# A change to a kernel

A Trainium2 kernel in raw Bass. Each change is traced through the code before it is run; then its result is given, and at the end why.

## The inputs

From the reference program:

~~~python
D_MODEL = 1024
BATCH = 1
SEQ = 256
DEPTH = 2
HEAD_DIM = 64
MIX_WIDTH = D_MODEL
MOBA_HEADS = 6
MLSTM_HEADS = 4
SWA_Q_HEADS = 6
SWA_KV_HEADS = 2
MOBA_WIDTH = MOBA_HEADS * HEAD_DIM
MLSTM_WIDTH = MLSTM_HEADS * HEAD_DIM
SWA_Q_WIDTH = SWA_Q_HEADS * HEAD_DIM
SWA_KV_WIDTH = SWA_KV_HEADS * HEAD_DIM
MOBA_BLOCK = 256
MOBA_TOPK = 3
MOBA_Q_CHUNK = 64
MLSTM_CHUNK = 64
CONV_WIDTH = 4
SWA_WINDOW = 128
ROPE_THETA = 10000.0
D_FF = 4 * D_MODEL
NORM_EPS = 1e-6
IN_SPLITS = (MOBA_WIDTH, MOBA_WIDTH, MOBA_WIDTH, SWA_Q_WIDTH, SWA_KV_WIDTH, SWA_KV_WIDTH, 2 * MLSTM_WIDTH, MLSTM_WIDTH, MLSTM_WIDTH, MLSTM_HEADS, MLSTM_HEADS)
IN_WIDTH = sum(IN_SPLITS)
GRID_W = 64
CTX_LEN = 256
N_Q_HEADS = 8
N_KV_HEADS = 2
GQA_GROUP = N_Q_HEADS // N_KV_HEADS
ATTN_WIDTH = N_Q_HEADS * HEAD_DIM
KV_WIDTH = N_KV_HEADS * HEAD_DIM
CONV_GROUPS = 4
CONV_WIDTH_2 = CONV_GROUPS * 64
CONV_K = 3
FOURIER_GROUPS = 4
FOURIER_GROUP_DIM = 64
N_BRANCHES = 3
D_FF_2 = 4 * D_MODEL
Q_BLOCK = 128
def setup_inputs(seed=0):
    out = dict(first_inputs(seed))
    for name, value in second_inputs(seed + 1).items():
        if name != "x":
            out[name + "_2"] = value
    return out
def setup_inputs(seed=0):
    import zlib
    import numpy as np
    out = dict(_drawn_inputs(seed))
    spreads = {}
    factors = {'conv_b': 4.109,
     'igate_b': 41.654,
     'mlstm_norm': 4.577,
     'moba_q_norm': 8.0,
     'moba_k_norm': 8.0,
     'swa_q_norm': 8.0,
     'swa_k_norm': 8.0,
     'swa_sinks': 3.645,
     'ctx_2': 8.0,
     'c_ctx_2': 3.045,
     'b_mod_2': 4.688,
     'g_norm1_2': 4.441,
     'g_norm2_2': 3.526,
     'g_q_2': 8.0,
     'g_k_2': 8.0}
    for name, (base, spread) in spreads.items():
        noise = np.random.default_rng([zlib.crc32(name.encode()), seed]).standard_normal(out[name].shape)
        drawn = base * np.exp(spread * noise) if base else spread * noise
        out[name] = __import__('jax').numpy.asarray(drawn.astype(out[name].dtype))
    for name, factor in factors.items():
        out[name] = (out[name] * factor).astype(out[name].dtype)
    return out
~~~

## The kernel

This version passes the check below. Parts that the changes do not touch are left out, as marked.

~~~python
from contextlib import ExitStack
import numpy as np
import concourse.bass as bass
from concourse import mybir
F32 = mybir.dt.float32
F32R = mybir.dt.float32r
ALU = mybir.AluOpType
ACT = mybir.ActivationFunctionType
AX_X = mybir.AxisListType.X
P = 128
D = 1024
KT = D // P
S = 256
# ... lines 14 to 34 left out
RAW_N, HL_N = 3, 4
# ... lines 36 to 53 left out
class Layer:
    def __init__(self, l):
        c = LAYERS[-1].end if l else 0
        self.m_in = Slot(c, l > 0)
# ... lines 58 to 60 left out
        self.m_mlp = Slot(self.c_o + 4, True)
        self.c_mlp = self.m_mlp.next
# ... lines 63 to 66 left out
class Pass:
    def __init__(self, p):
        self.p, self.layer, self.stream = p, (0, 0, 1)[p], (1, 0, 0)[p]
        mini = p == 2
        self.mini = mini
        self.c = (PASSES[-1].end if p else LAYERS[-1].end) + mini
        self.m_in = Slot(self.c, p != 1)
        self.c_in = self.m_in.next
        self.m_o = Slot(self.c_in + 23, True)
        self.c_o = self.m_o.next
        self.m_mlp = Slot(self.c_o + 4, not mini)
        self.c_mlp = self.m_mlp.next
        self.end = self.c_mlp + 32
        self.g = GR1 * DEPTH + GR2 * p + mini
        self.u = UC1 * DEPTH + UC2 * p
        self.t = 12 * DEPTH + 14 * p + 4 * mini
        self.src = 3 * DEPTH + 4 * p + mini
        self.norm = 2 * DEPTH + 2 * p + mini
        self.pow = 5 * DEPTH + 3 * p + 2 * mini
        self.mlp = DEPTH + p
        self.qk = p + mini
        self.att = 16 * p
# ... lines 89 to 94 left out
NO_SLOT = Slot(0, False)
# ... lines 96 to 98 left out
        self.src, self.t, self.norm, self.pow = ((q.src - 1, q.t - 4, q.norm - 1, q.pow - 2) if mini else
                                                 (q.src, q.t, q.norm, q.pow))
# ... lines 101 to 103 left out
K_M = 384
# ... lines 105 to 107 left out
K_BD = K_CL + 4 * S
K_W = K_BD + 256
# ... lines 110 to 144 left out
def build(nc, a, out):
    with ExitStack() as ctx:
# ... lines 147 to 158 left out
        X = sb("X", [P, NT, D])
        at_ah = at[0]
        AH = sb("AH", [P, KT, S], F32R)
        AL = sb("AL", [P, KT, S], F32R)
        at_yn = at[0]
        YN = sb("YN", [P, NT, D])
# ... lines 165 to 173 left out
        CT = sb("CT", [P, K_W])
# ... lines 175 to 183 left out
        SEL = sb("SEL", [4, 2])
# ... lines 185 to 230 left out
        YA = sb("YA", [P, NT, 512], F32, at_yn + 4096)
        UB = sb("UB", [P, 3, 2, S], F32, at_pm)
        TM = sb("TM", [P, 2, 512], F32, at_pt)
# ... lines 234 to 236 left out
        CTX = sb("CTX", [P, NT, D])
# ... lines 238 to 244 left out
        YC = sb("YC", [P, 2, S])
        YF = sb("YF", [P, 2, S])
# ... lines 247 to 251 left out
        PS = ctx.enter_context(nc.psum_tensor("PS", [P, 8, 512], F32))
        s_cst = sem("constants_loaded")
        s_row = sem("parameter_rows_loaded")
# ... lines 255 to 257 left out
        s_lo = sem("chunk_split_done")
        s_used = sem("chunk_used")
        s_gfree = sem("group_evacuated")
        s_ufree = sem("ubank_evacuated")
        s_mrow = sem("mod_rows_copied")
        s_mcol = sem("mod_columns")
# ... lines 264 to 279 left out
        s_sq = sem("qk_squares")
# ... lines 281 to 332 left out
        s_fyc = sem("fourier_branch")
        s_yc = sem("conv_branch")
        s_yh = sem("branches_high")
        s_yl = sem("branches_low")
# ... lines 337 to 342 left out
        s_oe2 = sem("head2_output_copied")
# ... lines 344 to 381 left out
        def chunks2(q):
# ... lines 383 to 399 left out
            yield from mod_chunks(q.m_mlp)
# ... lines 401 to 405 left out
        def scaled_by(e):
            return norm_scale(e.q, 0, e.stream)
# ... lines 408 to 421 stand in the diff
                for k, (src, kt, n) in enumerate(chunks1(l)):
                    c = LAYERS[l].m_in.c + k
                    load(c, src, kt, n)
                    if c == LAYERS[-1].c_mlp:
                        sp.wait_ge(s_src, 3 * l + 2)
                        sp.dma_start(CTX[:, :, :], a["ctx_2"][0].rearrange("(t p) d -> p t d", p=P)).then_inc(s_ctx, 16)
            for q in PASSES:
                for k, (src, kt, n) in enumerate(chunks2(q)):
                    c = q.c - q.mini + k
                    load(c, src, kt, n)
            sp.wait_ge(s_out, 32)
# ... lines 433 to 453 left out
        def _(act):
            def cast(dst, src):
                return nc.scalar.copy(dst, src)
# ... lines 457 to 461 left out
            n_cst, n_row = [0], [0]
            def const(dst, src):
                act.dma_start(dst, src).then_inc(s_cst, 16)
                n_cst[0] += 1
# ... lines 466 to 473 stand in the diff
            const(PR0[72:80, :], a["c_ctx_2"].rearrange("(k p) -> k p", p=P))
            const(PR0[80:112, :], a["conv_w"].rearrange("l j (k p) -> (l j k) p", p=P))
# ... lines 476 to 481 stand in the diff
            rows(IFB[:, :, 0:4], a["igate_b"])
            rows(IFB[:, :, 4:8], a["fgate_b"])
# ... lines 484 to 486 left out
            assert n_cst[0] == N_CONST and n_row[0] == N_ROWS
            def parameters():
                act.wait_ge(s_par, 1)
                cast(PAR[:, 0:120], PS[:, 6, 0:120])
                cast(PAR[:, 128:236], PS[:, 7, 0:108]).then_inc(s_parc, 1)
                act.wait_ge(s_parc, 1)
            def silu_c():
                nc.scalar.activation(SGC[:, :], PAR[:, 64:80], ACT.Sigmoid).then_inc(s_cs, 1)
                act.wait_ge(s_cs, 2)
                cast(C4[:, :, 0:2], CS[:, :, :].rearrange("p s k -> p k s")).then_inc(s_c4, 1)
            def split(c):
                act.wait_ge(s_raw[c % RAW_N], 16 * (c // RAW_N + 1))
                act.wait_ge(s_used, c + 1)
                n = chunk_words(c)
                cast(HI[:, c % HL_N, 0:n], RAW[:, c % RAW_N, 0:n]).then_inc(s_hi, 1)
# ... lines 502 to 508 left out
            def high(n, scale=None, shift=None, steps=range(4)):
                for s in steps:
                    act.wait_ge(s_tp, n + s - steps[0] + 1)
                    dst = AH[:, 2 * s:2 * s + 2, :].rearrange("p a n -> p (a n)")
                    if scale is None:
                        cast(dst, PS[:, 6 + s % 2, :]).then_inc(s_thi, 1)
# ... lines 515 to 524 left out
                    else:
                        link(last)
                        cast(dst, TMP[:, s % 2, :]).then_inc(s_thi, 1)
            def copy_group(pair, c, dst, n):
                act.wait_ge(s_used, c + 1 + HL_N)
                for t in range(NT):
                    last = cast(dst[:, t, :], PS[:, 2 * pair + t, 0:n])
                last.then_inc(s_gfree, 1)
# ... lines 533 to 535 left out
            def rows_out(m, banks):
                if m.here:
                    for j in range(2):
                        act.wait_ge(s_used, m.c + 2 * j + 2 + HL_N)
                        cast(ROWS[0:4, j, :], PS[0:4, banks[j], :]).then_inc(s_mrow, 1)
                    ahead(m.c + 2)
                    ahead(m.c + 3)
            def mlp(q, c, u):
                e = EARLY.get(q)
                for i in range(4):
                    for j in range(8):
# ... lines 547 to 555 left out
                        if j < 4:
                            act.wait_ge(s_used, c + 8 * i + j + 1 + HL_N)
# ... lines 558 to 561 left out
            for l in range(DEPTH):
                L = LAYERS[l]
                c0, g0, u0, t0, h0 = L.c_in, GR1 * l, UC1 * l, 3 * l, 12 * l
# ... lines 565 to 567 left out
                else:
                    act.wait_ge(s_gfree, g0 + 2)
# ... lines 570 to 580 left out
                for k in range(12):
# ... lines 582 to 584 left out
                    if k in (1, 2):
                        act.wait_ge(s_used, c0 + k + 1 + HL_N)
# ... lines 587 to 596 left out
                    if k == 6:
                        act.wait_ge(s_gfree, g0 + 5)
# ... lines 599 to 607 left out
                    if k == 9:
                        copy_group(0, c0 + k, Z[:, :, 1536:1792], 256)
                        act.wait_ge(s_gfree, g0 + 7)
                        nc.scalar.activation(QK[:, :, 12:NQK, :].rearrange("p t h d -> p t (h d)"),
                                             Z[:, :, C_SQ:C_SV], ACT.Square).then_inc(s_sq, 1)
                    if k == 11:
                        copy_group(1, c0 + k, Z[:, :, Z_LV:Z_GATE], 512)
                        act.wait_ge(s_gfree, g0 + 8)
# ... lines 616 to 624 left out
                def weights_turned(j):
                    act.wait_ge(s_mt, 3 * l + j + 1)
                    cast(PTM[:, j, :, :].rearrange("p a n -> p (a n)"), PS[:, 6 + MT_BANK[j], :]).then_inc(s_mtc, 1)
# ... lines 628 to 640 left out
                for h in range(14):
# ... lines 642 to 650 left out
                    if h == 4:
                        act.wait_ge(s_qk, 2 * l + 2)
                        cast(QK[:, :, NQK, :], QK[:, :, NQK - 1, :])
                        cast(QK[:, :, NQK + 1, :], QK[:, :, NQK - 2, :]).then_inc(s_qsw, 1)
# ... lines 655 to 671 left out
                act.wait_ge(s_gfree, g0 + 8 + 2)
# ... lines 673 to 682 left out
            def gate_rows(n, banks):
                act.wait_ge(s_gt, n + 1)
                cast(GTB[:, 0:512], PS[:, banks[0], :])
                cast(GTB[:, 512:1024], PS[:, banks[1], :]).then_inc(s_gtc, 1)
            for q in PASSES:
                c0, g0, R = q.c_in, q.g, CTX if q.stream else X
                if q.p == 0:
                    act.wait_ge(s_scl, 1)
                if q.mini:
                    ahead(q.c - 1)
                    act.wait_ge(s_gfree, q.g - 1 + 2)
                    sum_squares(X)
                    copy_group(0, q.c - 1, ZN[:, :, N_K:1024], 256)
                    act.wait_ge(s_gfree, q.g + 2)
# ... lines 697 to 699 left out
                    spare(q.m_in, 0)
                elif q.p == 0:
                    spare(q.m_in, 0)
                    act.wait_ge(s_gfree, q.g + 2)
                    sum_squares(R)
                if q.p != 1:
                    spare(q.m_in, 1)
                    high(q.t, *norm_scale(q, 0, q.stream))
                if q.mini:
                    act.wait_ge(s_qk2, q.qk)
                    cast(QK2[:, :, 10, :], QK2[:, :, 9, :])
                    cast(QK2[:, :, 11, :], QK2[:, :, 8, :]).then_inc(s_qw2, 1)
                rows_out(q.m_in, (0, 2))
# ... lines 713 to 718 stand in the diff
                        act.wait_ge(s_used, c0 + k + 1 + HL_N)
                        cast(UB[:, k, :, :].rearrange("p a n -> p (a n)"), PS[:, 4 + (q.u + k) % 2, :]).then_inc(s_ufree, 1)
                    if k == 0 and q.mini:
                        keys_out(q.qk - 1, 3 * (q.qk - 1), 1)
                    if k == 3:
                        copy_group(0, c0 + k, ZN[:, :, N_F:N_Q], 256)
                    if k == 5:
                        copy_group(1, c0 + k, ZN[:, :, N_Q:N_K], 512)
                    if k == 6:
                        copy_group(0, c0 + k, ZN[:, :, N_K:1024], 256)
                        act.wait_ge(s_gfree, g0 + 3 + 2)
# ... lines 730 to 733 left out
                        for j in range(2):
                            last = cast(A12[:, j, :, :].rearrange("p a n -> p (a n)"), PS[:, 6 + j, :])
                        last.then_inc(s_fac, 1)
                    if k == 7:
                        act.wait_ge(s_fy, q.p + 1)
                        cast(YF[:, :, :].rearrange("p a n -> p (a n)"), PS[:, 6, :]).then_inc(s_fyc, 1)
                    if k >= 8 and k % 2 == 0:
                        j = k // 2 - 4
                        act.wait_ge(s_used, c0 + k + 1 + HL_N)
# ... lines 743 to 749 stand in the diff
                        for j in range(2):
                            act.wait_ge(s_qt2, qt0 + j + 1)
                            cast(QT2[:, 2 * j:2 * j + 2, :].rearrange("p a n -> p (a n)"),
                                 PS[:, 6 + j, :]).then_inc(s_qc2, 1)
                        keys_out(q.qk, qt0 + 2, q.stream)
                    for v in units(k):
                        if v < 16:
                            h, t = divmod(v, 2)
                            n = 256 if q.stream else 512
                            act.wait_ge(s_n2, q.att + v + 1)
                            act.wait_ge(s_t2, q.att + v + 1)
                            nc.scalar.activation(PM[:, v % 2, 0:n], PS[:, 4 + v % 2, 0:n], ACT.Exp,
                                                 bias=NM2[:, h, t:t + 1], accum_out=SM2[:, h, t:t + 1]).then_inc(s_e2, 1)
                        if v >= 4:
# ... lines 764 to 774 stand in the diff
                        high(q.t + 4, steps=(2, 3))
                spare(q.m_o, 0)
                spare(q.m_o, 1)
                high(q.t + 6)
                gate_rows(2 * q.p, (2, 3))
                rows_out(q.m_o, (4, 5))
                for k in range(4):
                    ahead(q.c_o + k)
                spare(q.m_mlp, 0)
                act.wait_ge(s_gfree, g0 + 17 + 2)
# ... lines 785 to 791 left out
            for half in range(2):
                act.wait_ge(s_gfree, LP.g + GR2 - 1 + half + 2)
# ... lines 794 to 797 left out
        def _(dve):
# ... lines 799 to 803 left out
            tt, ts, stt = nc.vector.tensor_tensor, nc.vector.tensor_scalar, nc.vector.scalar_tensor_tensor
# ... lines 805 to 807 left out
            def split(c):
                dve.wait_ge(s_hi, c + 1)
                n = chunk_words(c)
                tt(LO[:, c % HL_N, 0:n], RAW[:, c % RAW_N, 0:n], HI[:, c % HL_N, 0:n].bitcast(F32),
                   ALU.subtract).then_inc(s_lo, 1)
# ... lines 813 to 815 left out
            def norm(n, m, src):
                dve.wait_ge(s_ss, n + 1)
                ts(MS[:, 0:2], SSQ[:, :], 1.0 / D, EPS, ALU.mult, ALU.add).then_inc(s_ms, 1)
# ... lines 819 to 822 left out
            def low(n, scale=None, shift=None, steps=range(4)):
                for s in steps:
# ... lines 825 to 827 left out
                    dve.wait_ge(s_thi, n + s - steps[0] + 1)
# ... lines 829 to 839 left out
                    else:
                        tt(lo, full, hi, ALU.subtract).then_inc(s_tlo, 1)
            def add_group(c, half, res=X, gate=None, g=None):
                dve.wait_ge(s_used, c + 1 + HL_N)
                cols = slice(512 * half, 512 * half + 512)
                src = [PS[:, 2 * half + t, :] for t in range(NT)]
                if gate is not None:
                    dve.wait_ge(s_gfree, g + 2)
# ... lines 848 to 850 left out
                    src = [TM[:, t, :] for t in range(NT)]
                for t in range(NT):
                    last = tt(res[:, t, cols], src[t], res[:, t, cols], ALU.add)
                last.then_inc(s_gfree, 1)
# ... lines 855 to 858 left out
            def mod_out(m, banks):
                if m.here:
                    for j in range(2):
                        g = m.g + j
                        l, k = g // 12, 4 * (g % 12)
                        dve.wait_ge(s_mcol, g + 1)
                        tt(MOD[:, l, k:k + 4, :], PS[:, banks[j], 0:8].rearrange("p (c s) -> p c s", s=2),
                           PAR[:, 128 + 48 * l + k:132 + 48 * l + k].unsqueeze(2).to_broadcast((P, 4, 2)),
                           ALU.add).then_inc(s_modc, 1)
# ... lines 868 to 875 left out
            def mlp(q, c, u, m):
                e = EARLY.get(q)
                for i in range(4):
                    for j in range(8):
# ... lines 880 to 888 left out
                        if j < 4:
# ... lines 890 to 896 left out
                            tt(HIDL[:, j // 2, cols:cols + 2, :].rearrange("p a n -> p (a n)"),
                               U2[:, j % 2, :], hid.bitcast(F32), ALU.subtract).then_inc(s_hl, 1)
# ... lines 899 to 905 left out
            dve.wait_ge(s_row, 16 * N_ROWS)
# ... lines 907 to 910 left out
            tt(C4[:, :, 2:4], CS[:, :, :].rearrange("p s k -> p k s"), C4[:, :, 0:2].bitcast(F32),
               ALU.subtract).then_inc(s_c4, 1)
            for l in range(DEPTH):
                L = LAYERS[l]
                c0, g0, u0, t0, h0 = L.c_in, GR1 * l, UC1 * l, 3 * l, 12 * l
# ... lines 916 to 926 left out
                def qk_squares(r):
                    q, z, n, _ = parts(r)
                    dve.wait_ge(s_sq, 2 * l + r + 1)
                    link(nc.vector.tensor_reduce(MS[:, 0:2 * n].rearrange("p (t h) -> p t h", t=NT), q, AX_X, ALU.add))
                    ts(MS[:, 0:2 * n], MS[:, 0:2 * n], 1.0 / DH, EPS, ALU.mult, ALU.add).then_inc(s_ms, 1)
                def qk_norm(r):
                    q, z, n, gains = parts(r)
                    dve.wait_ge(s_rs, 5 * l + 2 + r)
                    rs = RS[:, 0:2 * n].rearrange("p (t h) -> p t h", t=NT).unsqueeze(3)
                    link(tt(q, z, rs.to_broadcast((P, NT, n, DH)), ALU.mult))
                    for i, (h1, h2) in enumerate(gains):
                        qh = QK[:, :, h1:h2, :]
                        g = GN[:, l:l + 1, 2 * r + i:2 * r + i + 1, :].to_broadcast((P, NT, h2 - h1, DH))
                        last = tt(qh, qh, g, ALU.mult)
                    link(last)
                def qk_sin(r):
                    q, z, n, _ = parts(r)
                    sin = CT[:, K_R1 + 64:K_R1 + 128].rearrange("p (t h d) -> p t h d", t=NT, h=1)
                    b = sin.to_broadcast((P, NT, n, 32))
                    tt(z[:, :, :, 0:32], q[:, :, :, 32:64], b, ALU.mult)
                    link(tt(z[:, :, :, 32:64], q[:, :, :, 0:32], b, ALU.mult))
# ... lines 948 to 954 left out
                def convolve(*js):
                    wc = lambda j, q: PAR[:, 80 + 16 * l + 4 * j + q:81 + 16 * l + 4 * j + q]
                    for j in js:
                        for q in range(4):
                            if j == 0:
                                last = ts(CV[:, q, :], XP[:, q, 0:S], wc(0, q), PAR[:, 112 + 4 * l + q:113 + 4 * l + q],
                                          ALU.mult, ALU.add)
                            else:
                                last = stt(CV[:, q, :], XP[:, q, j:j + S], wc(j, q), CV[:, q, :], ALU.mult, ALU.add)
                        last.then_inc(s_cv, 1) if j == 3 else link(last)
                zero_m, caus = CT[:, K_M:K_M + 128], CT[:, K_M + 128:K_M + 256]
                f = G8[:, :, 4:8]
                for k in range(12):
                    ahead(c0 + k)
                    if k == 1:
                        dve.wait_ge(s_gfree, g0 + 3)
                        link(tt(G8[:, :, :], Z[:, :, Z_GATE:ZW], IFB[:, l:l + 1, :].to_broadcast((P, NT, 8)), ALU.add))
                        stt(GT1[:, :, :], f, -1.0, f, ALU.mult, ALU.min).then_inc(s_ga, 1)
                        mod_out(L.m_in, (2, 3))
                    if k == 2:
                        dve.wait_ge(s_gl, l + 1)
                        stt(GT2[:, :, :], f, 0.0, GT1[:, :, :], ALU.min, ALU.subtract).then_inc(s_lf, 1)
                    if k == 3:
                        dve.wait_ge(s_b, l + 1)
                        link(nc.vector.tensor_copy(BS[:, :, :], PS[:, 6, 0:8].rearrange("p (t h) -> p t h", t=NT)))
                        link(tt(ES[:, :, :], G8[:, :, 0:4], BS[:, :, :], ALU.subtract))
                        for t in range(NT):
# ... lines 982 to 990 stand in the diff
                            m = (zero_m if j == 1 else caus).unsqueeze(1).to_broadcast((P, ML_H, P))
                            last = tt(ME[:, j, :, :], PS[:, 6 + j // 2, :].rearrange("p (h n) -> p h n", h=ML_H), m,
# ... lines 993 to 995 left out
                    if k == 6:
                        link(tt(RMX[:, 1, :], RMX[:, 1, :], RMX[:, 2, :], ALU.max))
                        link(ts(RR[:, :, :], RMX[:, 0:2, :], 0.0, None, ALU.max))
                        for j in range(3):
                            last = tt(ME[:, j, :, :], ME[:, j, :, :],
# ... lines 1001 to 1017 stand in the diff
                for j in range(3):
                    for b in range(2):
# ... lines 1020 to 1024 left out
                def divide(col, h1):
                    link(nc.vector.reciprocal(RIN[:, h1:h1 + 6, :], SUM[:, h1:h1 + 6, :]))
                    y = YN[:, :, col:col + 6 * DH].rearrange("p t (h d) -> p t h d", h=6)
# ... lines 1028 to 1030 left out
                for h in range(13):
                    if h < 12:
# ... lines 1033 to 1040 left out
                        if h < MOBA_H:
                            ts(NB[:, h, :], MX[:, h % 2, :], -ISC, None, ALU.mult).then_inc(s_nb, 1)
# ... lines 1043 to 1070 left out
                    if h == 9:
# ... lines 1072 to 1075 left out
                        ts(MS[:, 0:8], MS[:, 0:8], 1.0 / DH, EPS, ALU.mult, ALU.add).then_inc(s_ms, 1)
# ... lines 1077 to 1113 left out
            def head_squares(q, n, h1):
# ... lines 1115 to 1118 left out
                ts(MS[:, 0:w], MS[:, 0:w], 1.0 / DH, EPS, ALU.mult, ALU.add).then_inc(s_ms, 1)
# ... lines 1120 to 1136 left out
            for q in PASSES:
                c0, g0, R = q.c_in, q.g, CTX if q.stream else X
                if q.mini:
# ... lines 1140 to 1144 left out
                    spare(q.m_in, 1)
                    low(q.t, *norm_scale(q, 0, q.stream))
                    spare(q.m_in, 2, 3)
                if q.p == 0:
                    spare(q.m_in, 0)
                    norm(q.norm, q.pow, R)
                    spare(q.m_in, 1)
                    low(q.t, *norm_scale(q, 0, q.stream))
                    spare(q.m_in, 2, 3)
                for k in range(19):
                    ahead(c0 + k)
                    if k == 0:
# ... lines 1157 to 1162 stand in the diff
                        wc = lambda j, b: PAR[:, 224 + 6 * q.layer + 2 * j + b:225 + 6 * q.layer + 2 * j + b]
                        for b in range(2):
                            last = ts(YC[:, b, :], CXP[:, b, 0:S], wc(0, b), None, ALU.mult)
                        link(last)
                    if k in (4, 5):
                        for b in range(2):
                            last = stt(YC[:, b, :], CXP[:, b, k - 3:k - 3 + S], wc(k - 3, b), YC[:, b, :], ALU.mult,
                                       ALU.add)
                        link(last)
                        if k == 5:
                            tt(YC[:, :, :], YC[:, :, :], UB[:, 0, :, :], ALU.mult).then_inc(s_yc, 1)
# ... lines 1174 to 1176 left out
                    if k == 8 and q.stream == 0:
# ... lines 1178 to 1186 left out
                        tt(qk[:, :, :, 0:32], qk[:, :, :, 0:32], z[:, :, :, 0:32], ALU.subtract)
                        tt(qk[:, :, :, 32:64], qk[:, :, :, 32:64], z[:, :, :, 32:64], ALU.add).then_inc(s_qk2, 1)
                    for v in units(k):
                        n = 256 if q.stream else 512
                        if v < 16:
                            h, t = divmod(v, 2)
                            dve.wait_ge(s_s2, q.att + v + 1)
                            nc.vector.tensor_reduce(NM2[:, h, t:t + 1], PS[:, 4 + v % 2, 0:n], AX_X, ALU.max,
                                                    negate=True).then_inc(s_n2, 1)
                        if 2 <= v < 18:
# ... lines 1197 to 1205 stand in the diff
                    y = YA[:, t, :].rearrange("p (h d) -> p h d", h=QH)
                    last = tt(y, y, RN2[:, :, t].unsqueeze(2).to_broadcast((P, QH, DH)), ALU.mult)
                last.then_inc(s_src, 1)
                for k in range(19, 23):
                    b, halfs = ((0, (0, 1)), (1, (0, 1)), (2, (0,)), (2, (1,)))[k - 19]
                    ahead(c0 + k)
                    for half in halfs:
                        if b < 2 and half == 0:
                            dve.wait_ge(s_bg, 2 * q.p + b + 1)
                        else:
                            dve.wait_ge(s_used, c0 + k + 1 + HL_N)
# ... lines 1217 to 1221 left out
                        last.then_inc(s_gfree, 1)
                        if b > 0:
                            dve.wait_ge(s_gfree, g0 + 9 + 2 * b + half + 1 + 2)
# ... lines 1225 to 1232 left out
                dve.wait_ge(s_src, q.src + 3)
# ... lines 1234 to 1246 left out
                dve.wait_ge(s_gfree, g0 + 17 + 2)
# ... lines 1248 to 1250 left out
                spare(q.m_mlp, 2, 3)
                mlp(q.mlp, q.c_mlp, q.u + 3, q.m_mlp)
                dve.wait_ge(s_gtc, 2 * q.p + 2)
                for half in range(2):
                    add_group(q.c_mlp + 30 + half, half, R, GTB, g0 + 17 + half)
        @block.tensor
        def _(pe):
            mm = nc.tensor.matmul
            pe.wait_ge(s_cst, 16 * N_CONST)
# ... lines 1260 to 1268 stand in the diff
                    if m.here and s == 2:
                        mod_chunk(m, 3, banks)
                    pe.wait_ge(s_tlo, n + s + 1)
                    for k in range(2):
                        for t in range(NT):
                            col = 128 * (2 * (s + first) + k)
                            last = nc.tensor.transpose(PS[:, 6 + (s + first) % 2, 256 * k + 128 * t:256 * k + 128 * t + 128],
                                                       src[:, t, col:col + 128], IDM)
                    last.then_inc(s_tp, 1)
                return n
# ... lines 1279 to 1287 left out
            def tokens_out(c, k, bank, kt, n, ah, al, first, last, ts=None, tile=0):
# ... lines 1289 to 1299 left out
                ins.then_inc(s_used, 1)
            def features_out(c, k, bank, ah, al, ts=None):
# ... lines 1302 to 1312 left out
                ins.then_inc(s_used, 1)
            def group(g, c, k, n=512):
                pe.wait_ge(s_gfree, g + 1)
# ... lines 1316 to 1320 left out
            def mod_chunk(m, j, banks):
# ... lines 1322 to 1327 left out
                last.then_inc(s_used, 1)
            def mod_columns(m, banks):
                if m.here:
                    for j in range(2):
                        pe.wait_ge(s_mrow, m.g + j + 1)
                        for k in range(4):
                            last = mm(PS[:, banks[j], 2 * k:2 * k + 2], ROWS[0:4, j, 128 * k:128 * k + 128], SEL[:, :],
                                      start=True, stop=True)
                        last.then_inc(s_mcol, 1)
# ... lines 1337 to 1359 left out
            for l in range(DEPTH):
                L = LAYERS[l]
                c0, g0, u0, t0, h0 = L.c_in, GR1 * l, UC1 * l, 3 * l, 12 * l
                pe.wait_ge(s_ufree, u0 + 2)
                pe.wait_ge(s_gfree, g0 + 2)
                ts = transposes(t0, 4 * t0, YN, m=L.m_in, banks=(2, 3))
# ... lines 1366 to 1372 left out
                for k in range(3, 12):
                    g = g0 + (k - 1) // 2 if k < 10 else g0 + 5
                    pe.wait_ge(s_gfree, g + 1)
# ... lines 1376 to 1391 left out
                pe.wait_ge(s_gfree, g0 + 5 + 2)
# ... lines 1393 to 1418 left out
                pe.wait_ge(s_gfree, g0 + 6 + 2)
# ... lines 1420 to 1480 left out
                ts = transposes(t0 + 1, 4 * t0 + 4, YN, m=L.m_o)
                pe.wait_ge(s_gfree, g0 + 6 + 1)
                half_group(L.c_o, L.c_o, 0, 0, ts=ts)
                mod_columns(L.m_o, (4, 5))
# ... lines 1485 to 1492 stand in the diff
                    pe.wait_ge(s_qc2, n + j + (2 if len(steps) == 1 or j == 2 else 1))
                    for k in range(2):
# ... lines 1495 to 1499 left out
            def gate_rows(n, banks):
                pe.wait_ge(s_dgb, n + 1)
                for j in range(2):
                    last = mm(PS[:, banks[j], :], ONES, DGB[:, 4 * j:4 * j + 4, :].rearrange("p k n -> p (k n)"),
                              start=True, stop=True)
                last.then_inc(s_gt, 1)
            for q in PASSES:
                c0, g0 = q.c_in, q.g
                qt0 = 3 * q.p + (1 if q.mini else 0)
                if q.mini:
                    pe.wait_ge(s_gfree, g0 - 1 + 1)
# ... lines 1511 to 1518 stand in the diff
                    if k == 0 and q.mini:
                        pe.wait_ge(s_qw2, q.qk)
                        turn_heads(qt0 - 1, ((8, 6),))
                    if k == 0:
                        mod_columns(q.m_in, (0, 2))
                    if k == 1:
                        mod_done(q.m_in)
                pe.wait_ge(s_gfree, g0 + 1)
                tokens_out(c0 + 3, c0 + 3, 0, KT, 256, AH, AL, True, True)
                pe.wait_ge(s_gfree, g0 + 2)
                for h in range(2):
                    half_group(c0 + 4 + h, c0 + 4 + h, 1, h)
                pe.wait_ge(s_gfree, g0 + 3)
                tokens_out(c0 + 6, c0 + 6, 0, KT, 256, AH, AL, True, True)
                for f in range(2):
                    for b in range(2):
                        for t in range(NT):
                            tab = CT[:, K_CL + 2 * S * f + S * t:K_CL + 2 * S * f + S * t + S]
# ... lines 1537 to 1539 left out
                for k in range(7, 19):
                    if k % 2:
                        pe.wait_ge(s_gfree, g0 + 3 + (k - 7) // 2 + 2)
                    half_group(c0 + k, c0 + k, 0, (k - 7) % 2)
                    if k == 7:
                        pe.wait_ge(s_fac, q.p + 1)
                        for b in range(2):
                            for f in range(2):
# ... lines 1548 to 1554 stand in the diff
                        pe.wait_ge(s_qc2, qt0 + 3 + 2)
                    n = 256 if q.stream else 512
                    for v in units(k):
                        if v < 16:
                            h, t = divmod(v, 2)
                            r = 64 * (h % 2)
                            pe.wait_ge(s_e2, q.att + v + 1)
# ... lines 1562 to 1564 left out
                        if 2 <= v < 18:
                            pe.wait_ge(s_e2, q.att + v - 2 + 1 + 2)
                            pe.wait_ge(s_p2, q.att + v - 2 + 1)
# ... lines 1568 to 1571 left out
                        if v >= 4:
                            h, t = divmod(v - 4, 2)
                            pe.wait_ge(s_p2, q.att + v - 4 + 1 + 2)
                            pe.wait_ge(s_oe2, q.att + v - 4 + 1)
                            for j in range(n // 128):
                                last = mm(PS[:, 2 + v % 2, 0:DH], PTS[:, v % 2, 128 * j:128 * j + 128],
                                          VB[:, j + 2 * q.stream, DH * (h // 4):DH * (h // 4) + DH],
# ... lines 1579 to 1590 stand in the diff
                                o, cols = PS[:, 2 * half + t, :], slice(512 * half, 512 * half + 512)
                                th, tl = (w[:, 2 * b + j, 128 * t:128 * t + 128] for w in (AH, AL))
                                mm(o, th, hi[:, j, cols], start=j == 0, stop=False)
                                mm(o, th, lo[:, j, cols], start=False, stop=False)
                                last = mm(o, tl, hi[:, j, cols], start=False, stop=j == 1)
                        last.then_inc(s_used if half else s_bg, 1)
                    if b == 0:
                        ts = transposes(q.src + 1, q.t + 4, YA, (2, 3))
                tile_split(ts, 2)
                for half in range(2):
                    pe.wait_ge(s_gfree, g0 + 13 + half + 1)
                    c = c0 + 21 + half
                    tokens_out(c, c, 2 * half, 4, 512, AH[:, 4:8, :], AL[:, 4:8, :], True, True)
                ts = transposes(q.src + 2, q.t + 6, M2, m=q.m_o)
                pe.wait_ge(s_gfree, g0 + 15 + 2)
                gate_rows(2 * q.p, (2, 3))
                for half in range(2):
                    if half == 1:
                        pe.wait_ge(s_gtc, 2 * q.p + 1)
                    pe.wait_ge(s_gfree, g0 + 15 + half + 1)
                    for h in range(2):
                        half_group(q.c_o + 2 * half + h, q.c_o + 2 * half + h, half, h, ts=None if half else ts)
# ... lines 1613 to 1623 stand in the diff
          "w_four_out_2", "w_attn_out_2", "w_o_2", "w_ff1_2", "w_ff2_2"]
def kernel(**inputs):
    import concourse.bacc as bacc
# ... lines 1627 to 1629 left out
    for name in INPUTS:
        v = np.ascontiguousarray(inputs[name])
        arrays[f"in_{name}"] = v
        args[name] = nc.dram_tensor(f"in_{name}", v.shape, mybir.dt.from_np(v.dtype), kind="ExternalInput").ap()
    table = shape_constants()
    arrays["constants"] = table
    args["constants"] = nc.dram_tensor("constants", table.shape, F32, kind="ExternalInput").ap()
    pairs = np.tile(np.eye(2, dtype=np.float32), (2, 1))
    arrays["selector"] = pairs
    args["selector"] = nc.dram_tensor("selector", pairs.shape, F32, kind="ExternalInput").ap()
# ... lines 1640 to 1642 left out
~~~

## The check

Each version is built for the chip and then run in the instruction-level simulator with its race detector on. The run must end, and the outputs must be finite and agree with the reference within bounds. A version can fail by a data race, a semaphore race, a deadlock, NaN or inf, wrong values, a read of memory that it has not written, or a refusal by the build. The simulator fills memory that was never written with NaN and refuses most reads of bytes that still belong to an earlier tile.

## Change 1, to the kernel above

~~~diff
--- before.py
+++ after.py
@@ -408,14 +408,17 @@
         def norm_scale(q, n, stream):
             return (lambda k: SCL[:, q.layer, n, k, stream:stream + 1],
                     lambda k: MOD[:, q.layer, M_SH[n] + k, stream:stream + 1])
+        UNITS = (0, 3, 6, 9, 11, 13, 15, 17, 20)
         def units(k):
-            return range(2 * (k - 10), 2 * (k - 10) + (4 if k == 18 else 2)) if k >= 10 else ()
+            return range(*UNITS[k - 11:k - 9]) if k >= 11 else ()
         block = ctx.enter_context(nc.Block())
         @block.sync
         def _(sp):
             sp.dma_start(X[:, :, :], a["x"][0].rearrange("(t p) d -> p t d", p=P)).then_inc(s_xin, 16)
             def load(c, src, kt, n):
                 sp.wait_ge(s_lo, c + 1)
+                if c == 1:
+                    sp.wait_ge(s_cst, 16 * N_CONST)
                 dst = RAW[:, c % RAW_N, 0:kt * n].rearrange("p (a n) -> p a n", a=kt)
                 sp.dma_start(dst, src).then_inc(s_raw[c % RAW_N], 16)
             for l in range(DEPTH):
@@ -466,8 +469,7 @@
             def rows(dst, src):
                 act.dma_start(dst, src.partition_broadcast(P)).then_inc(s_row, 16)
                 n_row[0] += 1
-            const(CT[:, :], a["constants"])
-            const(SEL[:, :], a["selector"])
+            const(CT[:, 0:K_M], a["constants"][:, 0:K_M])
             for name, row, n in (("ln1", 0, 16), ("ln2", 16, 16), ("g_norm1_2", 32, 16), ("g_norm2_2", 48, 16)):
                 const(PR0[row:row + n, :], a[name].rearrange("l (k p) -> (l k) p", p=P))
             const(PR0[64:72, :], a["c_2"].rearrange("l (k p) -> (l k) p", p=P))
@@ -476,6 +478,9 @@
             const(PR0[112:120, :], a["conv_b"].rearrange("l (k p) -> (l k) p", p=P))
             const(PR1[0:96, :], a["b_mod_2"].rearrange("l (k p) -> (l k) p", p=P))
             const(PR1[96:108, :], a["w_conv_2"].rearrange("l j (k p) -> (l j k) p", p=P))
+            const(SEL[:, :], a["selector"])
+            act.dma_start(CT[:, K_M:K_W], a["constants"][:, K_M:K_W]).then_inc(s_row, 16)
+            n_row[0] += 1
             for i, name in enumerate(("moba_q_norm", "moba_k_norm", "swa_q_norm", "swa_k_norm")):
                 rows(GN[:, :, i, :], a[name])
             rows(MN[:, :, :], a["mlstm_norm"].rearrange("l h d -> l (h d)"))
@@ -713,6 +718,12 @@
                 qt0 = 3 * q.p + (1 if q.mini else 0)
                 for k in range(19):
                     ahead(c0 + k)
+                    if k == 18:
+                        act.wait_ge(s_yc, q.p + 1)
+                        act.wait_ge(s_fyc, q.p + 1)
+                        act.wait_ge(s_used, c0 + 18 + HL_N)
+                        cast(AH[:, 0:2, :], YC[:, :, :])
+                        cast(AH[:, 2:4, :], YF[:, :, :]).then_inc(s_yh, 1)
                     if k == 0 and q.p == 1:
                         act.wait_ge(s_gfree, q.g + 2)
                     if k < 3:
@@ -743,7 +754,7 @@
                         for t in range(NT):
                             last = nc.scalar.activation(GA[:, t, 512 * j:512 * j + 512], PS[:, t, :], ACT.Tanh, scale=0.5)
                         last.then_inc(s_gfree, 1)
-                    if k == 9:
+                    if k == 10:
                         act.wait_ge(s_qk2, q.qk + 1)
                         cast(QK2[:, :, 10, :], QK2[:, :, 9, :])
                         cast(QK2[:, :, 11, :], QK2[:, :, 8, :]).then_inc(s_qw2, 1)
@@ -764,11 +775,6 @@
                             h, t = divmod(v - 4, 2)
                             act.wait_ge(s_o2, q.att + v - 4 + 1 + 2)
                             cast(YA[:, t, DH * h:DH * h + DH], PS[:, 2 + v % 2, 0:DH]).then_inc(s_oe2, 1)
-                act.wait_ge(s_yc, q.p + 1)
-                act.wait_ge(s_fyc, q.p + 1)
-                act.wait_ge(s_used, c0 + 19 + HL_N)
-                cast(AH[:, 0:2, :], YC[:, :, :])
-                cast(AH[:, 2:4, :], YF[:, :, :]).then_inc(s_yh, 1)
                 for k in range(19, 23):
                     ahead(c0 + k)
                     if k == 19:
@@ -982,9 +988,10 @@
                             last = tt(DG[:, t, :, :], IDM.unsqueeze(1).to_broadcast((P, ML_H, P)),
                                       ES[:, t, :].unsqueeze(2).to_broadcast((P, ML_H, P)), ALU.mult)
                         last.then_inc(s_dg, 1)
-                    if k == 4:
                         dve.wait_ge(s_ufree, u0 + 2 + 2)
                         convolve(0)
+                    if k == 4:
+                        convolve(1)
                     if k == 5:
                         dve.wait_ge(s_eb, l + 1)
                         for j in range(3):
@@ -1001,17 +1008,17 @@
                                       RR[:, (j + 1) // 2, :].unsqueeze(2).to_broadcast((P, ML_H, P)), ALU.subtract)
                         last.then_inc(s_me, 1)
                         tt(GT2[:, :, :], BS[:, :, :], RR[:, :, :], ALU.add).then_inc(s_mem, 1)
-                        convolve(1)
+                        convolve(2)
                     if k == 7:
-                        convolve(2, 3)
+                        convolve(3)
+                        qk_squares(0)
                     if k == 8:
-                        qk_squares(0)
+                        qk_norm(0)
+                    if k == 9:
+                        qk_sin(0)
                         dve.wait_ge(s_sg, l + 1)
                         tt(CV[:, :, :], CV[:, :, :], SG[:, :, :], ALU.mult).then_inc(s_lqk, 1)
-                    if k == 9:
-                        qk_norm(0)
                     if k == 10:
-                        qk_sin(0)
                         qk_cos(0)
                 dve.wait_ge(s_mex, l + 1)
                 dve.wait_ge(s_ms3, l + 1)
@@ -1157,6 +1164,10 @@
                         mod_out(q.m_in, (0, 2))
                         if q.mini:
                             norm_scales(1, 1)
+                    if k == 18:
+                        dve.wait_ge(s_yh, q.p + 1)
+                        tt(AL[:, 0:2, :], YC[:, :, :], AH[:, 0:2, :].bitcast(F32), ALU.subtract)
+                        tt(AL[:, 2:4, :], YF[:, :, :], AH[:, 2:4, :].bitcast(F32), ALU.subtract).then_inc(s_yl, 1)
                     if k == 3:
                         dve.wait_ge(s_ufree, q.u + 3 + 2)
                         link(tt(CXP[:, :, 1:1 + S], UB[:, 1, :, :], UB[:, 2, :, :], ALU.mult))
@@ -1197,9 +1208,6 @@
                             dve.wait_ge(s_t2, q.att + v - 2 + 1 + 2)
                             dve.wait_ge(s_o2, q.att + v - 2 + 1)
                             nc.vector.tensor_copy(PTS[:, v % 2, 0:n], PS[:, 6 + v % 2, 0:n]).then_inc(s_p2, 1)
-                dve.wait_ge(s_yh, q.p + 1)
-                tt(AL[:, 0:2, :], YC[:, :, :], AH[:, 0:2, :].bitcast(F32), ALU.subtract)
-                tt(AL[:, 2:4, :], YF[:, :, :], AH[:, 2:4, :].bitcast(F32), ALU.subtract).then_inc(s_yl, 1)
                 dve.wait_ge(s_oe2, q.att + 16 + 2)
                 link(nc.vector.reciprocal(RN2[:, :, :], SM2[:, :, :]))
                 for t in range(NT):
@@ -1260,9 +1268,11 @@
             nc.tensor.transpose(PS[:, 6, 0:120], PR0[0:120, :], IDM[0:120, 0:120])
             nc.tensor.transpose(PS[:, 7, 0:108], PR1[0:108, :], IDM[0:108, 0:108]).then_inc(s_par, 1)
             pe.wait_ge(s_parc, 1)
-            def transposes(source, n, src, steps=range(4), m=NO_SLOT, banks=(4, 5), first=0):
+            def transposes(source, n, src, steps=range(4), m=NO_SLOT, banks=(4, 5), first=0, free=0):
                 if m.here:
                     for j in range(3):
+                        if free and j != 1:
+                            pe.wait_ge(s_gfree, free - (j == 0))
                         mod_chunk(m, j, banks)
                 pe.wait_ge(s_src, source + 1)
                 for s in range(len(steps)):
@@ -1485,8 +1495,7 @@
                 half_group(L.c_o + 1, L.c_o + 1, 0, 1, ts=ts)
                 mod_done(L.m_o)
                 group(g0 + 7, L.c_o + 2, L.c_o + 2)
-                pe.wait_ge(s_gfree, g0 + 8 + 2)
-                ts = transposes(t0 + 2, 4 * t0 + 8, YN, m=L.m_mlp, banks=(0, 2))
+                ts = transposes(t0 + 2, 4 * t0 + 8, YN, m=L.m_mlp, banks=(0, 2), free=g0 + 8 + 2)
                 mlp(l, L.c_mlp, u0 + 2, L.m_mlp, ts)
             def turn_heads(n, steps):
                 for j, (h, bank) in enumerate(steps):
@@ -1511,8 +1520,7 @@
                     tokens_out(q.c - 1, q.c - 1, 0, KT, 256, AH, AL, True, True, q.t - 4)
                 ts = q.t
                 if q.p != 1:
-                    pe.wait_ge(s_gfree, g0 + 2)
-                    transposes(q.src, q.t, YN, m=q.m_in, banks=(0, 2))
+                    transposes(q.src, q.t, YN, m=q.m_in, banks=(0, 2), free=g0 + 2)
                 for k in range(3):
                     pe.wait_ge(s_ufree, q.u + k + 1)
                     features_out(c0 + k, c0 + k, 4 + (q.u + k) % 2, AH, AL, None if k else ts)
@@ -1548,7 +1556,7 @@
                                 last = mm(PS[:, 6, 256 * b:256 * b + 256], CT[:, K_BD + 128 * f:K_BD + 128 * f + 128],
                                           A12[:, f, b, :], start=f == 0, stop=f == 1)
                         last.then_inc(s_fy, 1)
-                    if k == 9:
+                    if k == 10:
                         pe.wait_ge(s_qw2, q.qk + 1)
                         pe.wait_ge(s_fyc, q.p + 1)
                         turn_heads(qt0, ((0, 6), (4, 7), (8, 6)))
@@ -1579,12 +1587,13 @@
                                           start=j == 0, stop=j == n // 128 - 1)
                             last.then_inc(s_o2, 1)
                 pe.wait_ge(s_yl, q.p + 1)
-                pe.wait_ge(s_oe2, q.att + 16 + 2)
                 for b in range(2):
                     c = c0 + 19 + b
                     arrived(c)
                     hi, lo = slot(c, 2, D)
                     for half in range(2):
+                        if b == 0 and half == 1:
+                            pe.wait_ge(s_oe2, q.att + 16 + 2)
                         pe.wait_ge(s_gfree, g0 + 9 + 2 * b + half + (2 if b == 0 and half == 0 else 1))
                         for t in range(NT):
                             for j in range(2):
@@ -1613,11 +1622,11 @@
                         if half == 0 and h == 0:
                             mod_columns(q.m_o, (4, 5))
                 mod_done(q.m_o)
+                ts = transposes(q.src + 3, q.t + 10, YN, m=q.m_mlp, banks=(0, 2), free=g0 + 17 + 2)
                 pe.wait_ge(s_gfree, g0 + 17 + 2)
-                ts = transposes(q.src + 3, q.t + 10, YN, m=q.m_mlp, banks=(0, 2))
                 gate_rows(2 * q.p + 1, (1, 3))
                 mlp(q.mlp, q.c_mlp, q.u + 3, q.m_mlp, ts)
-N_CONST, N_ROWS = 12, 10
+N_CONST, N_ROWS = 12, 11
 INPUTS = ["x", "ln1", "w_in", "conv_w", "conv_b", "igate_b", "fgate_b", "mlstm_norm", "moba_q_norm", "moba_k_norm",
           "swa_q_norm", "swa_k_norm", "swa_sinks", "w_out", "ln2", "w_up", "w_down", "c_2", "ctx_2", "c_ctx_2",
           "w_mod_2", "b_mod_2", "g_norm1_2", "g_norm2_2", "w_in_2", "w_conv_2", "g_q_2", "g_k_2", "w_conv_out_2",
~~~

### Trace

1. Hunks in order.
- `UNITS`/`units(k)`: attention units move from k=10..18 to k=11..18.
- `load`: at c==1, SP waits `s_cst`.
- Constants: `CT[:, 0:K_M]` stays on `s_cst`; `CT[:, K_M:K_W]` goes on `s_row`; `SEL` moves.
- ACT: the YC/YF casts into `AH[:, 0:4]` move to k==18 with wait `c0 + 18 + HL_N`; the key block moves from k=9 to 10.
- DVE layer: the convolve, qk_squares, qk_norm, qk_sin and `s_lqk` steps shift.
- DVE pass: the `AL[:, 0:4]` subtractions move to k==18.
- PE: `transposes` gains `free`, with waits on `s_gfree` before mod chunks 0 and 2; it is used at three calls.
- PE: turn_heads moves to k==10; the `s_oe2` wait moves to b==0, half==1.
- `N_ROWS` becomes 11.

2. Units. k=11 takes `UNITS[0:2]` = (0,3), giving 0,1,2. k=14 takes `UNITS[3:5]` = (9,11). k=18 takes `UNITS[7:9]` = (17,20), giving 17,18,19. All 20 trips occur once, in order, and ACT, DVE and PE share the function. k=10 gives (). The first score needs QT2, which ACT copies at k=10; PE waits `s_qc2, qt0 + 3 + 2` there. Within k=10 the PE issues half_group(10) before waiting `s_qw2`, and ACT's gate evacuation waits only on that chunk, so no cycle forms.

3. Constant counts. `s_cst`: CT, four names, c_2, c_ctx_2, conv_w, conv_b, b_mod_2, w_conv_2, SEL make 12. `s_row` gains one, 11. DVE reads the masks after `s_row, 16 * N_ROWS`. The PE reads K_CL and K_BD only in the passes, after `s_src` increments from DVE, which has passed that wait. SP's wait on `s_cst` has ACT's unconditional DMAs behind it.

4. Does the cast at k==18 overwrite AH that chunk c0+18 still reads? The wait c0+18+4 means chunk c0+17 used, since a used chunk c stands as c+1+HL_N. Chunk c0+18 is `half_group(..., 0, (18-7)%2)` = half 1; chunk c0+17 is half 0. The body of half_group is left out, but two chunks forming one 512-wide group, each a half of the K tiles, put half 1 on tiles 4..7. The write touches tiles 0..3. DVE writes `AL[:, 0:4]` after `s_yh`, so the same bound covers it. YC comes with `s_yc` (DVE, k=5), YF with `s_fyc` (ACT, k=7).

5. Can k==18 deadlock? PE reaches chunk c0+17 after units(16) = 13,14, whose exps ACT issued at k=16, and after the gate group evacuated at k=16. ACT's wait is therefore met without anything ACT does later. DVE waits `s_yh`, issued by ACT before its own units(18). No loop is found.

6. `s_oe2` shift. For b==0 half 0 writes banks 0,1; half 1 writes banks 2,3, where attention outputs lie (`PS[:, 2 + v % 2, ...]`). The wait now stands before half 1, and half 0 keeps `g0 + 9 + 2`. Closed.

7. DVE layer moves. convolve(0..3) stay ordered at k=3,4,6,7; convolve(0) keeps its `s_ufree` wait, fed by ACT at k=1,2. qk_squares(0), qk_norm, qk_sin and qk_cos keep their order. ACT's Sigmoid for `s_sg` is left out; only the shown order is judged.

8. `free`. A gfree count of g+3 means group g evacuated: the counter starts with 2, and `group(g)` waits g+1 for g-2. mod chunks 0,1 go to banks[0] = 0 and chunks 2,3 to banks[1] = 2 (rows_out reads banks[j] after chunk 2j+1). Thus the wait before j=0 must cover the last user of bank 0.

9. Layer call, free = g0+10. j=0 waits g0+9: group g0+6 evacuated, pair 0 (`half_group(L.c_o, L.c_o, 0, 0)`). j=2 waits g0+10: group g0+7, the following group on the other pair. Good. The last call, free = g0+19: j=0 waits g0+18, group g0+15 on pair 0 (`half_group(..., half, h)` with half 0); j=2 waits for g0+16 on pair 1. For the mini pass `m_mlp` is absent, and the wait kept after transposes covers gate_rows. Good.

10. m_in call, `free=g0 + 2`, p=0. j=0 waits g0+1: group g0-2, the final layer's MLP half 0, pair 0. j=2 waits g0+2: group g0-1, half 1. Good.

11. The same call for the mini pass, p=2. `self.g = GR1 * DEPTH + GR2 * p + mini`, so one extra group g0-1 precedes. Its code is `pe.wait_ge(s_gfree, g0 - 1 + 1)` then `tokens_out(q.c - 1, q.c - 1, 0, KT, 256, ...)`: it writes banks 0 and 1. MLP half 1 is g0-2 on pair 1, half 0 is g0-3. `m_in = Slot(self.c, p != 1)` is here for p=2. So j=0 waits g0+1, which says that g0-2 (banks 2,3) was evacuated. The occupant of bank 0 is g0-1, evacuated at count g0+2. The pair order is reversed relative to what `free - (j == 0)` assumes.

12. Is another order present? ACT does `ahead(q.c - 1)`, waits `q.g - 1 + 2` = g0+1, sum_squares(X), then `copy_group(0, q.c - 1, ZN[:, :, N_K:1024], 256)`, whose increment makes g0+2. Count g0+1 is thus reached before the copy, so PE's j=0 wait can pass at once. PE goes straight from tokens_out to `mod_chunk(m, 0, (0, 2))`; the `s_src` wait comes after mod chunks 0 to 2, and `s_gfree >= g0+2` only at j=2. The interior of mod_chunk is left out; weight arrival is the natural wait there, and the look-ahead splits are called before copy_group, so it gives no order after the copy. mod chunks 0 and 1 write `PS[0:4, 0, :]` while ACT reads `PS[:, 0, 0:256]`. The Trainium skill's PSUM page says that a TensorE write and a ScalarE read in one bank and quadrant at once is a collision, and nothing in hardware arbitrates. Removing the old `pe.wait_ge(s_gfree, g0 + 2)` took the only order away.

13. Ranking. The unordered PE write against ACT's read of bank 0 in the mini pass is the fault; overwritten K rows 0..3 would follow from the same race. No earlier deadlock, count or unwritten read was found. The forecast is a data race on PSUM bank 0.

Verdict before the run: it fails with a data race (chance of passing: 6 in 100).

### Result

The version failed with a data race.

~~~text
PsumBankConflict: PSUM bank conflict (core 0): Activation READ(PS) and the earlier PE WRITE(PS) both use PSUM bank 0, partitions 0-31, and nothing orders them: the earlier instruction is PE instruction #8377 and engine Activation is only synchronized with PE instructions through #8376.
Prior Instruction I-14927 :  PE Matmult wait:S[chunk_split_done]>=259 out=[dt.float32@PS_set:[[4096, 4], [1, 512]]] in=[dt.float32r@HI_50_set+6144:[[8192, 128], [1, 512]], dt.float32r@C4_70_set:[[32, 128], [1, 4]]] start_tensor_calc=True stop_tensor_calc=False tile_size=(128, 32) tile_position=(0, 0) 
Current Instruction I-2671 : ACT TensorCopy wait:S[chunk_used]>=259 out=[dt.float32@ZN_113_set+768:[[2048, 128], [1, 256]]] in=[dt.float32@PS_set:[[4096, 128], [1, 256]]] 
~~~

## Trying a fix

Steps 11 and 12 found it: `chunk_used>=259` marks chunk 254, the `copy_group` read of bank 0; PE #8377, 512 columns wide, is the first mod chunk write, one past #8376. Only the mini pass reverses the pairs, so its `g0 + 2` wait must return before chunk 0.

~~~diff
--- before.py
+++ after.py
@@ -1521,4 +1521,6 @@
                 ts = q.t
                 if q.p != 1:
+                    if q.mini:
+                        pe.wait_ge(s_gfree, g0 + 2)
                     transposes(q.src, q.t, YN, m=q.m_in, banks=(0, 2), free=g0 + 2)
                 for k in range(3):
~~~

Count `g0 + 2` is reached by the ACT copy of group `g0 - 1`, so bank 0 is read before any mod chunk writes it. The passing kernel waited for the same count at this place, so no new deadlock is expected. Pass 0 keeps its split waits, as do the other two calls. The remaining risk is a later fault inside the mini pass, such as the moved casts or attention units. Chance of passing: 93 in 100.

The patched version passed the check.

The run confirms that count `g0 + 2` before mod chunk 0 is enough in the mini pass, and it showed no second fault; the patched version was not run on a chip. The patch cures the fault with the order that bank 0 needs. It gives up the earlier start of mod chunks 0 and 1 in the mini pass, where both `free` waits are now already met. Pass 0 and the other two calls keep theirs, and no other place shows the slip.

## Why change 1 failed

The deciding rule, from the Trainium skill's PSUM page, is that two engines need an order on one bank and quadrant; the different columns or rows that they use do not matter. Before the change, one wait for the later count stood ahead of all the mod chunks, so it held whichever pair was emptied last. That page records an unarbitrated hardware error and mostly wrong reads, so on a chip the result would be at risk if the accesses overlap in time, and also if the PE write lands before ACT has read rows 0 to 3 (not run).

The trace in hindsight. The forecast was right. Steps 11 and 12 decided it, and both hold. Recounted: 12 constants, 11 rows, 20 units, c0+22 for chunk c0+17, and g0+18 and g0+19 for groups g0+15 and g0+16. Step 4 rests on the left-out body of `half_group`, step 7 leaves the Sigmoid open, step 8 takes the starting value 2 from left-out lines, and step 12 left the inside of `mod_chunk` open. The message settles the last: nothing inside it orders its write after the ACT read. The patched version keeps the changes of steps 2 to 7, so in the simulator they are covered.

To carry over. When one wait on an evacuation counter is split into an earlier count for the first bank, name for every caller which group last held that bank; one extra group in a single pass reverses the alternation.
